# Transformer layers: token mixer, gated feed-forward, gated embedding, windowed attention

A Trainium2 kernel in raw Bass, and a series of changes to it. Each change is traced through the code, then its result is given.

The kernel writes one instruction stream per engine and orders them only with semaphores. The sync engine streams weight chunks into eight `w_raw` slots; the scalar engine copies each chunk to `w_hi`, the vector engine forms the remainder `w_lo`, and the tensor engine's progress through chunks is counted in `used`, with unit results in `acc` banks emptied under `left`. Activations reach feature layout through tensor-engine transposes into the two `tp` banks: `tp_ready` announces a half, `high` on the scalar engine raises `feat_hi`, `low` on the vector engine follows it, and `tp_left` frees the bank. The gpsimd engine builds `ident` and `flip`, loads parameters and answers reciprocal-square-root requests through `want` and `got`. The attention loop scores into the two `sp` banks and passes each round between engines with `scores`, `scored`, `smax` and `expd`.

## The inputs

The reference program's inputs, by name, type and shape:

~~~text
x: float32 [1, 256, 2048]
p: float32 [1, 1, 256, 256]
norm_mix_g: float32 [1, 2048]
w_in: float32 [1, 2048, 4096]
sgu_ln_g: float32 [1, 4, 128]
sgu_ln_b: float32 [1, 4, 128]
sgu_w: float32 [1, 4, 128, 128]
sgu_b: float32 [1, 4, 128]
sc_conv_w: float32 [1, 3, 512]
cf_conv_w: float32 [1, 31, 512]
cf_conv_b: float32 [1, 512]
cf_ln_g: float32 [1, 512]
cf_ln_b: float32 [1, 512]
pool_w: float32 [1, 4, 128, 128]
pool_scale: float32 [1, 512]
w_out: float32 [1, 2048, 2048]
norm_ffn_g: float32 [1, 2048]
w_gate: float32 [1, 2048, 5632]
w_up: float32 [1, 2048, 5632]
w_down: float32 [1, 5632, 2048]
norm_ple_g: float32 [1, 2048]
w_ple_gate: float32 [1, 2048, 2048]
w_ple_proj: float32 [1, 256, 2048]
final_norm_g: float32 [2048]
rel_bias_2: float32 [32, 32]
swa_norm_2: float32 [1, 2048]
swa_w_in_2: float32 [1, 2048, 4608]
swa_q_gain_2: float32 [1, 64]
swa_k_gain_2: float32 [1, 64]
swa_sinks_2: float32 [1, 32]
swa_w_out_2: float32 [1, 2048, 2048]
rwkv_norm_2: float32 [0, 2048]
rwkv_mix_2: float32 [0, 6, 2048]
rwkv_w_in_2: float32 [0, 4, 2048, 2048]
rwkv_w0_2: float32 [0, 2048]
rwkv_w_lora1_2: float32 [0, 2048, 96]
rwkv_w_lora2_2: float32 [0, 96, 2048]
rwkv_a0_2: float32 [0, 2048]
rwkv_a_lora1_2: float32 [0, 2048, 96]
rwkv_a_lora2_2: float32 [0, 96, 2048]
rwkv_k_k_2: float32 [0, 2048]
rwkv_k_a_2: float32 [0, 2048]
rwkv_r_k_2: float32 [0, 32, 64]
rwkv_gn_w_2: float32 [0, 2048]
rwkv_gn_b_2: float32 [0, 2048]
rwkv_w_out_2: float32 [0, 2048, 2048]
mlstm_norm_2: float32 [0, 2048]
mlstm_w_in_2: float32 [0, 2048, 8208]
mlstm_b_i_2: float32 [0, 8]
mlstm_b_f_2: float32 [0, 8]
mlstm_h_gain_2: float32 [0, 8, 256]
mlstm_w_out_2: float32 [0, 2048, 2048]
fox_norm_2: float32 [0, 2048]
fox_w_in_2: float32 [0, 2048, 8224]
fox_b_f_2: float32 [0, 32]
fox_q_gain_2: float32 [0, 64]
fox_k_gain_2: float32 [0, 64]
fox_w_out_2: float32 [0, 2048, 2048]
~~~

## The kernel

This version passes the check below. Parts that the changes do not touch are left out, as marked.

~~~python
import numpy as np
from contextlib import ExitStack
import concourse.bass as bass
import concourse.mybir as mybir
F32 = mybir.dt.float32
F32R = mybir.dt.float32r
ALU = mybir.AluOpType
ACT = mybir.ActivationFunctionType
AX = mybir.AxisListType.X
P = 128
D = 2048
S = 256
T = S // P
CW = 512
NG = D // CW
KT = D // P
CK = 2
FF = 5632
EPS = 1e-6
RAW = 8
SPL = 4
TAPS = 31
WINDOWS = (2, 4, 8, 16)
HD = 64
HG = 8
MASKED = -1e30
IN_ORDER = (6, 5, 2, 4, 3, 7, 1, 0)
U_G, U_A, U_H, U_CG, U_BG, U_D, U_V, U_U = range(8)
OUT_ROWS = (4, 6, 12, 14, 0, 2, 8, 10)
SWA_ORDER = (4, 0, 1, 2, 3, 5, 6, 7, 8)
UNITS = [(8, e) for e in "adadaaaa"]
UNITS += [(1, "a")] * 4
UNITS += [(8, "d")] * 4
FFN_UNIT = len(UNITS)
# ... lines 35 to 38 left out
PLE_UNIT = len(UNITS)
UNITS += [(8, "a")] * 4
SWA_UNIT = len(UNITS)
UNITS += [(8, "a")] * 9
SO_UNIT = len(UNITS)
UNITS += [(8, "d")] * 4
START = [sum(n for n, _ in UNITS[:u]) for u in range(len(UNITS) + 1)]
PROJ_UNIT, OUT_UNIT = 8, 12
HALVES = "dd" + "xx" * 4 + "dx" + "aa" + "aa" + "dd" + "aa" + "xx" + "dd" + "aa" + "xx"
H_VEC, H_X, H_INIT, H_HC, H_SC, H_BG, H_PZ, H_PO, H_CB, H_CN, H_OA = 0, 2, 10, 12, 14, 16, 18, 20, 22, 24, 26
H_FFN = len(HALVES)
HALVES += "xx" * 4
H_HID = len(HALVES)
HALVES += "xx" * 11
H_PLE = len(HALVES)
HALVES += "xx" * 4
H_SWA = len(HALVES)
HALVES += "xx" * 4
H_K = len(HALVES)
HALVES += "aa"
H_Q, H_PT, H_PV, H_OG = {}, {}, {}, {}
# ... lines 60 to 77 left out
ROUNDS = ((0, 0, 8, 1), (1, 0, 4, 2), (1, 4, 4, 2))
class Lap:
    def __init__(self, oct=0, a=0, d=0, h=0):
        self.oct, self.a, self.d, self.h = oct, a, d, h
    @classmethod
    def at(cls, r, j=0):
        return cls(12 * r + 2 * j, 4 * r + j, 8 * r + j, 8 * r + 2 * j)
ONCE = Lap()
# ... lines 86 to 98 left out
def pool_counts():
    return np.array([[min(t + 1, w) for w in WINDOWS for t in range(16)]], np.float32)
def build(nc, x, p, norm_mix_g, w_in, sgu_ln_g, sgu_ln_b, sgu_w, sgu_b, sc_conv_w, cf_conv_w,
# ... lines 102 to 104 left out
    def rows(w):
        return w.rearrange("l (k p) n -> p (l k) n", p=P)
# ... lines 107 to 110 left out
    with ExitStack() as ctx:
        def sb(name, shape, dt=F32):
            return ctx.enter_context(nc.sbuf_tensor(name, shape, dt))
        def bank(name):
            return ctx.enter_context(nc.psum_tensor(name, [P, 512], F32))
        def sem(name):
            return ctx.enter_context(nc.semaphore(name))
# ... lines 118 to 126 left out
        def tok(i):
            return tile[i][:].rearrange("p (t n) -> p t n", t=T)
        def feat(i):
            return tile[i][:].rearrange("p (k n) -> p k n", k=4)
# ... lines 131 to 155 left out
        V_MIX, V_FFN, V_PLE, V_FIN, V_SWA = 0, 16, 32, 48, 64
        V_CB, V_LG, V_LB, V_SC, V_PS, V_SB, V_Q, V_K = 80, 84, 88, 92, 104, 108, 112, 113
        R_X, R_SGU, R_CONF, R_FFN, R_PLE, R_FIN, R_SWA, R_K, R_Q = range(9)
# ... lines 159 to 202 left out
        def wait_left(eng, u, lap=ONCE):
            e = UNITS[u][1]
            n = sum(1 for _, o in UNITS[:u + 1] if o == e)
            eng.wait_ge(left[e], n + (lap.a if e == "a" else lap.d))
        def wait_unit(eng, u, lap=ONCE):
            eng.wait_ge(used, START[u + 1] + 8 * lap.oct)
        def taker(h):
            return "a" if HALVES[h] == "a" else "d"
        def wait_half_left(eng, h, lap=ONCE):
            n = sum(1 for i in range(h + 1) if taker(i) == taker(h))
            eng.wait_ge(tp_left[taker(h)], n + (lap.h if taker(h) == "d" else 0))
        def wait_half(eng, h, lap=ONCE):
            eng.wait_ge(tp_ready, h + 1 + lap.h)
        def hi_count(h):
            return sum(1 for i in range(h + 1) if HALVES[i] == "x")
        def half_tile(h):
            return tp[h % 2][:].rearrange("p (k n) -> p k n", k=2)
        block = ctx.enter_context(nc.Block())
        @block.sync
        def _(sp_):
            def load(s, view, k, col, lap=ONCE):
                if s >= RAW:
                    sp_.wait_ge(lo_ready, s - RAW + 1 + 8 * lap.oct)
                sp_.dma_start(w_raw[:, s % RAW], view[:, bass.ds(k, CK), bass.ds(col, CW)]).then_inc(
                    raw_in[s % RAW], 16)
            for j in range(NG):
                sp_.dma_start(resid[:, :, CW * j:CW * (j + 1)], x_v[:, :, CW * j:CW * (j + 1)]).then_inc(x_in[j], 16)
                for c in (2 * j, 2 * j + 1):
                    load(c, win_v, CK * c, CW * IN_ORDER[0])
            for u in range(1, 8):
                for c in range(8):
                    load(START[u] + c, win_v, CK * c, CW * IN_ORDER[u])
            for j in range(NG):
                load(START[PROJ_UNIT + j], wpp_v, 0, CW * j)
            for j in range(NG):
                for c in range(8):
                    load(START[OUT_UNIT + j] + c, wout_v, OUT_ROWS[c], CW * j)
            def load_pair(s, col, lap=ONCE):
                for c in range(8):
                    load(s + c, wg_v, CK * c, col, lap)
                for c in range(8):
                    load(s + 8 + c, wu_v, CK * c, col, lap)
            load_pair(START[FFN_UNIT], 0)
            with sp_.Fori(0, 2) as r:
                with sp_.Fori(0, 3) as j:
                    load_pair(START[FFN_UNIT + 2], (r * 4 + j) * CW + CW, Lap.at(r, j))
                for d in range(4):
                    for c in range(8):
                        load(START[FFN_UNIT + 8 + d] + c, wd_v, r * KT + CK * c, CW * d, Lap.at(r))
                load_pair(START[FFN_UNIT + 12], r * (4 * CW) + 4 * CW, Lap.at(r))
            base = FFN_UNIT + 26
            with sp_.Fori(0, 2) as j:
                load_pair(START[base], j * CW + 9 * CW, Lap(oct=2 * j))
            for d in range(4):
                for c in range(6):
                    load(START[base + 4 + d] + c, wd_v, 2 * KT + CK * c, CW * d)
            for j in range(NG):
                for c in range(8):
                    load(START[PLE_UNIT + j] + c, wpg_v, CK * c, CW * j)
            for j, col in enumerate(SWA_ORDER):
                for c in range(8):
                    load(START[SWA_UNIT + j] + c, swi_v, CK * c, CW * col)
            for j in range(NG):
                for c in range(8):
                    load(START[SO_UNIT + j] + c, swo_v, CK * c, CW * j)
            for j in range(NG):
                wait_left(sp_, SO_UNIT + j)
                sp_.dma_start(out_v[:, :, CW * j:CW * (j + 1)], resid[:, :, CW * j:CW * (j + 1)]).then_inc(stored, 16)
            sp_.wait_ge(stored, 16 * NG)
        vec_rows = ((V_MIX, norm_mix_g), (V_FFN, norm_ffn_g), (V_PLE, norm_ple_g), (V_SWA, swa_norm),
                    (V_CB, cf_conv_b), (V_LG, cf_ln_g), (V_LB, cf_ln_b), (V_PS, pool_scale))
        small_loads = [(tile[0][v:v + g.shape[1] // P, 0:P], g.rearrange("l (k p) -> (l k) p", p=P)) for v, g in vec_rows]
        small_loads += [
            (tile[0][V_FIN:V_FIN + KT, 0:P], final_norm_g.rearrange("(k p) -> k p", p=P)),
            (tile[0][V_SC:V_SC + 12, 0:P], sc_conv_w.rearrange("l k (c p) -> (l k c) p", p=P)),
# ... lines 278 to 280 left out
            (tile[1][0:TAPS * 4, 0:P], cf_conv_w.rearrange("l k (c p) -> (l k c) p", p=P)),
        ]
        other_loads = [
            (tile[7][:, 512:1024].rearrange("p (g n) -> p g n", g=4), pool_w.rearrange("l g c d -> c (l g) d")),
            (tile[6][:, 0:512].rearrange("p (h n) -> p h n", h=4), sgu_w.rearrange("l h t s -> t (l h) s")),
            (tile[5][:, 0:512].rearrange("p (t n) -> p t n", t=T), p.rearrange("l b (t p) n -> p (l b t) n", p=P)),
            (tile[4][0:32, 896:928], rel_bias), (tile[4][0:33, 0:384], buckets),
            (big[:, 0:512], sgu_ln_g.rearrange("l h d -> l (h d)").partition_broadcast(P)),
            (big[:, 512:1024], sgu_ln_b.rearrange("l h d -> l (h d)").partition_broadcast(P)),
            (sinks[:], swa_sinks.partition_broadcast(P)),
            (first16[:].rearrange("p g t -> p (g t)"), counts.partition_broadcast(P)),
        ]
        N_VEC, N_OTHER = 16 * len(small_loads), 16 * (len(small_loads) + len(other_loads))
        @block.gpsimd
        def _(pool):
            for dst, src in small_loads:
                pool.dma_start(dst, src).then_inc(params_in, 16)
            pool.memset(ident[:], 0.0).then_inc(consts, 1)
            pool.memset(flip[:], 0.0).then_inc(consts, 1)
            pool.memset(minus_half[:], -0.5).then_inc(consts, 1)
            pool.wait_ge(consts, 3)
            pool.memset(tile[4][32:33, 896:928], 1.0).then_inc(consts, 1)
            pool.wait_ge(consts, 4)
            pool.affine_select(out=ident[:], in_=ident[:], compare_op=ALU.not_equal, fill=1.0, base=0,
                               pattern=[[-1, P]], channel_multiplier=1).then_inc(consts, 1)
            pool.affine_select(out=flip[:], in_=flip[:], compare_op=ALU.not_equal, fill=1.0, base=1 - P,
                               pattern=[[1, P]], channel_multiplier=1).then_inc(consts, 1)
            for dst, src in other_loads:
                pool.dma_start(dst, src).then_inc(late_in, 16)
            pool.wait_ge(late_in, 16 * len(other_loads))
            causal = tile[6][:, 0:512].rearrange("p (h n) -> p h n", h=4)
            pool.affine_select(out=causal, in_=causal, compare_op=ALU.is_ge, fill=0.0, base=0,
                               pattern=[[0, 4], [-1, P]], channel_multiplier=1).then_inc(masked, 1)
            def rsqrt(k, src, n, scale):
                pool.wait_ge(want, k + 1)
                pool.tensor_scalar(eps_ms[:, k, 0:n], src, scale, EPS, ALU.mult, ALU.add).then_inc(eps_done, 1)
                pool.wait_ge(eps_done, k + 1)
                pool.tensor_tensor(rs[:, k, 0:n], eps_ms[:, k, 0:n], minus_half[:, 0:n], ALU.pow).then_inc(got, 1)
            rsqrt(R_X, ms[:, R_X, 0:T], T, 1.0 / D)
            pool.wait_ge(bias_sb, 1)
            pool.dma_start(bias_rows, tile[4][0:32, 512:896]).then_inc(bias_out, 16)
            rsqrt(R_SGU, mv[:, :, 1], 8, 1.0)
            rsqrt(R_CONF, cmv[:, :, 1], T, 1.0)
            pool.wait_ge(sgu_ready, 1)
            pool.dma_start(big[:, :], final_norm_g.rearrange("(l n) -> l n", l=1).partition_broadcast(P)).then_inc(bias_in, 16)
            for k in (R_FFN, R_PLE, R_FIN):
                rsqrt(k, ms[:, k, 0:T], T, 1.0 / D)
            rsqrt(R_SWA, ssq_x1[:], T, 1.0 / D)
            def load_bias(g):
                src = bass.AP(bias_rows.tensor, g * HG * 3 * P, [[1, P], [3 * P, HG], [1, 2 * P]])
                pool.dma_start(big[:].rearrange("p (h n) -> p h n", h=HG), src).then_inc(bias_in, 16)
            pool.wait_ge(x1_ready, 1)
            pool.wait_ge(bias_out, 16)
            load_bias(0)
            rsqrt(R_K, ms[:, R_K, 0:8], 8, 1.0 / HD)
            for g in range(4):
                rsqrt(R_Q + g, ms[:, R_Q + g, :], 16, 1.0 / HD)
                if g:
                    pool.wait_ge(scored, 3 * g)
                    load_bias(g)
        @block.scalar
        def _(act):
            def split(s, lap=ONCE):
                act.wait_ge(raw_in[s % RAW], 16 * (s // RAW + 1) + 16 * lap.oct)
                if s >= SPL:
                    act.wait_ge(used, s - SPL + 1 + 8 * lap.oct)
                act.activation(w_hi[:, s % SPL], w_raw[:, s % RAW], ACT.Copy).then_inc(hi_ready, 1)
            def take(u, dst, func, scale, lap=ONCE):
                wait_unit(act, u, lap)
                for t in range(T):
                    s_ = scale if isinstance(scale, float) else scale[:, t:t + 1]
                    last = act.activation(dst[:, t], acc[u % 2][t][:], func, scale=s_)
                last.then_inc(left["a"], 1)
            def high(h, dst, gains=None, lap=ONCE):
                for i in range(2):
                    wait_half(act, h + i, lap)
                    if gains is None:
                        last = act.activation(dst[:, 2 * i:2 * i + 2], half_tile(h + i), ACT.Copy)
                    else:
                        for k in range(2):
                            last = act.activation(dst[:, 2 * i + k], half_tile(h + i)[:, k], ACT.Copy,
                                                  scale=gains[:, 2 * i + k:2 * i + k + 1])
                    last.then_inc(feat_hi, 1)
            def copy(h, dst, scale=1.0):
                for i in range(2):
                    wait_half(act, h + i)
                    act.activation(dst[:, 512 * i:512 * (i + 1)], tp[(h + i) % 2][:], ACT.Copy,
                                   scale=scale).then_inc(tp_left["a"], 1)
            def square(row, j, junk=6):
                if row or j:
                    act.wait_ge(squares, 8 * row + 2 * j)
                for t in range(T):
                    act.activation(tok(junk)[:, t], resid[:, t, CW * j:CW * (j + 1)], ACT.Square,
                                   accum_out=ssq[:, row, t, j:j + 1]).then_inc(squares, 1)
            rx = rs[:, R_X]
            wait_half_left(act, H_VEC + 1)
            for u in range(8):
                for c in range(8):
                    s = START[u] + c
                    if u == 0 and c % 2 == 0:
                        high(H_X + c, yh[:, 2 * c:2 * c + 4], vec[:, V_MIX + 2 * c:V_MIX + 2 * c + 4])
                    split(s)
                    if u == 0 and c >= 4:
                        square(0, c - 4, junk=2)
                    if (u, c) == (1, 3):
                        act.wait_ge(got, R_X + 1)
                        take(U_G, tok(2), ACT.Sigmoid, rx)
                    if (u, c) == (1, 5):
                        wait_half(act, H_INIT + 1)
                        act.activation(hh[:, 12:14], half_tile(H_INIT + 1), ACT.Copy).then_inc(feat_hi, 1)
                        act.wait_ge(bias_psum, 1)
                        act.activation(tile[4][0:32, 512:896], sp[0][0:32, 0:384], ACT.Copy).then_inc(bias_sb, 1)
                    if (u, c) == (2, 7):
                        copy(H_HC, tile[0])
                    if (u, c) == (3, 3):
                        wait_left(act, U_A)
# ... lines 397 to 444 left out
            rf = rs[:, R_FFN]
            def pair(s, u, lap, kt=None, first=False, fresh=False):
                for c in range(16):
                    split(s + c, lap)
# ... lines 449 to 511 left out
            def exp(g, r):
                n = 3 * g + r
                _, h0, nh, nk = ROUNDS[r]
                act.wait_ge(smax, n + 1)
                sv = tile[(2, 6)[n % 2]][:].rearrange("p (h n) -> p h n", h=nh)
                for i in range(nh):
                    act.activation(sv[:, i], sv[:, i], ACT.Exp, bias=negm[:, n, i:i + 1],
                                   accum_out=ssum[:, n, i:i + 1])
                act.activation(ssink[:, n, 0:nh], ssink[:, n, 0:nh], ACT.Exp).then_inc(expd, 1)
            for v in range(9):
                for c in range(8):
# ... lines 523 to 531 left out
                    if (v, c) == (0, 7):
                        act.wait_ge(x1_ready, 5)
                        for t in range(T):
                            act.activation(wide[:, t], resid[:, t], ACT.Square,
                                           accum_out=ssq_x1[:, t:t + 1]).then_inc(squares, 1)
                    if (v, c) == (1, 3):
                        act.wait_ge(prod, 2)
                        take(SWA_UNIT, tok(0), ACT.Copy, rr)
                    if (v, c) == (1, 7):
                        act.wait_ge(kv_flipped, 1)
                        for t in range(T):
                            last = act.activation(tok(0)[:, t], sp[t][:], ACT.Copy)
                        last.then_inc(kv_ready, 1)
                    if (v, c) == (2, 5):
                        copy(H_K, tile[3])
# ... lines 547 to 552 left out
                    if c == 3 and 2 <= v <= 5:
                        take(SWA_UNIT + v - 1, tok(1), ACT.Copy, rr)
                    if c == 3 and v >= 6:
                        if v > 6:
                            act.wait_ge(og_ready, v - 6)
                        take(SWA_UNIT + v - 1, tok(1), ACT.Silu, rr)
                    if c == 3 and 3 <= v <= 6:
                        copy(H_PT[v - 3, 0], tile[7])
                    if c == 5 and 3 <= v <= 6:
                        copy(H_PT[v - 3, 1], tile[7])
                        exp(v - 3, 2)
                    if c == 6 and 2 <= v <= 5:
                        copy(H_Q[v - 2], tile[4], gqk[:, 0:1])
                    if c == 6 and v >= 6:
                        high(H_OG[v - 6], yh[:, 4 * (v - 6):4 * (v - 6) + 4])
            for j in range(NG):
                for c in range(8):
                    split(START[SO_UNIT + j] + c)
                    if (j, c) == (0, 3):
                        act.wait_ge(og_ready, 3)
                        take(SO_UNIT - 1, tok(1), ACT.Silu, rr)
                    if (j, c) == (0, 5):
                        high(H_OG[3], yh[:, 12:16])
        @block.vector
        def _(dve):
            steps = [0]
            def step(ins):
                steps[0] += 1
                ins.then_inc(vstep, 1)
                dve.wait_ge(vstep, steps[0])
            def split(s, lap=ONCE):
                dve.wait_ge(hi_ready, s + 1 + 8 * lap.oct)
                dve.tensor_tensor(w_lo[:, s % SPL], w_raw[:, s % RAW], w_hi[:, s % SPL].bitcast(F32),
                                  ALU.subtract).then_inc(lo_ready, 1)
            def low(h, dst, hi, gains=None, lap=ONCE, halves=2):
                for i in range(halves):
                    dve.wait_ge(feat_hi, hi_count(h + i) + lap.h)
                    if gains is None:
                        last = dve.tensor_tensor(dst[:, 2 * i:2 * i + 2], half_tile(h + i),
                                                 hi[:, 2 * i:2 * i + 2].bitcast(F32), ALU.subtract)
                    else:
                        for k in range(2):
                            f = 2 * i + k
                            last = dve.scalar_tensor_tensor(dst[:, f], half_tile(h + i)[:, k], gains[:, f:f + 1],
                                                            hi[:, f].bitcast(F32), ALU.mult, ALU.subtract)
                    last.then_inc(tp_left["d"], 1)
            def add_resid(u, j, lap=ONCE):
                wait_unit(dve, u, lap)
                for t in range(T):
                    cols = resid[:, t, CW * j:CW * (j + 1)]
                    last = dve.tensor_tensor(cols, acc[u % 2][t][:], cols, ALU.add)
                last.then_inc(left["d"], 1)
            def request(k, count):
                dve.wait_ge(squares, count)
                dve.tensor_reduce(ms[:, k, 0:T], ssq[:, {R_X: 0, R_FFN: 1, R_PLE: 2, R_FIN: 3}[k]], AX,
                                  ALU.add).then_inc(want, 1)
            rx = rs[:, R_X]
            for i, (dst, n) in enumerate(((vec, 114), (cw, TAPS * 4))):
                wait_half(dve, H_VEC + i)
                dve.tensor_copy(dst[:], tp[i][:, 0:n]).then_inc(tp_left["d"], 1)
            wait_half_left(dve, H_VEC + 1)
            def conv_steps(slot):
                for m in range(3 * slot, min(3 * slot + 3, 4 * TAPS)):
                    lag, f = m // 4, m % 4
                    w_ = cw[:, 4 * (TAPS - 1 - lag) + f:4 * (TAPS - 1 - lag) + f + 1]
                    src, dst = feat(0)[:, f, 0:S - lag], feat(1)[:, f, lag:S]
                    if lag == 0:
                        dve.tensor_scalar(dst, src, w_, vec[:, V_CB + f:V_CB + f + 1], ALU.mult,
                                          ALU.add).then_inc(conv, 1)
                    else:
                        dve.wait_ge(conv, m - 3)
                        dve.scalar_tensor_tensor(dst, src, w_, dst, ALU.mult, ALU.add).then_inc(conv, 1)
            for u in range(8):
                for c in range(8):
# ... lines 627 to 631 left out
                    if (u, c) == (1, 0):
                        request(R_X, 8)
                        dve.tensor_tensor(gfs[:], vec[:, V_FIN:V_FIN + KT], vec[:, V_SWA:V_SWA + KT],
                                          ALU.mult).then_inc(prod, 1)
                        dve.scalar_tensor_tensor(gqk[:], vec[:, V_Q:V_Q + 1], HD ** -0.5, vec[:, V_K:V_K + 1],
                                                 ALU.mult, ALU.mult)
                        dve.wait_ge(late_in, 16 * len(other_loads))
                        dve.reciprocal(rcount[:], first16[:])
                    if (u, c) == (1, 4):
                        wait_half(dve, H_INIT)
                        dve.tensor_copy(tile[7][:, 0:512], tp[H_INIT % 2][:]).then_inc(tp_left["d"], 1)
                    if (u, c) == (1, 5):
                        low(H_INIT + 1, hl[:, 12:14], hh[:, 12:14], halves=1)
# ... lines 645 to 673 left out
                    if (u, c) == (5, 7):
                        for i in range(2):
                            wait_half(dve, H_BG + i)
                            part = tile[5][:, 512 * i:512 * (i + 1)]
                            dve.tensor_tensor(part, part, tp[(H_BG + i) % 2][:], ALU.mult).then_inc(tp_left["d"], 1)
                    if (u, c) == (6, 1):
                        dve.wait_ge(mix_hi, 1)
# ... lines 681 to 736 left out
            for t in range(T):
                dve.tensor_scalar(tok(4)[:, t], tp[(H_CB + t) % 2][:], cmv[:, t, 0:1], rs[:, R_CONF, t:t + 1],
                                  ALU.subtract, ALU.mult).then_inc(tp_left["d"], 1)
            for j in range(NG):
                for c in range(8):
# ... lines 742 to 763 left out
            def hidden(u, lap=ONCE):
                wait_left(dve, u, lap)
                wait_unit(dve, u + 1, lap)
                for t in range(T):
                    last = dve.scalar_tensor_tensor(tok(1)[:, t], acc[(u + 1) % 2][t][:], rf[:, t:t + 1],
                                                    tok(0)[:, t], ALU.mult, ALU.mult)
                last.then_inc(left["d"], 1)
            def pair(s, lap, before, half=None, kt=None, first=False):
                for c in range(16):
                    split(s + c, lap)
                    if c == 3:
                        before()
                    if first and c == 5:
                        low(H_FFN + 6, yl[:, 12:16], yh[:, 12:16], vec[:, V_FFN + 12:V_FFN + 16])
                        request(R_FFN, 16)
                    if kt is not None and c == 5:
                        low(half, hl[:, bass.ds(kt, 4)], hh[:, bass.ds(kt, 4)], None, lap)
# ... lines 781 to 812 left out
            def add_gated(j):
                wait_left(dve, PLE_UNIT + j)
                step(dve.tensor_tensor(tok(0), tok(0), wide[:, :, CW * j:CW * (j + 1)], ALU.mult))
                cols = resid[:, :, CW * j:CW * (j + 1)]
                dve.tensor_tensor(cols, cols, tok(0), ALU.add).then_inc(x1_ready, 1)
            for j in range(NG):
                for c in range(8):
# ... lines 820 to 830 left out
            def query_stats(g):
                wait_left(dve, SWA_UNIT + 1 + g)
                step(dve.tensor_tensor(tile[5][:], tile[1][:], tile[1][:], ALU.mult))
                dve.tensor_reduce(ms[:, R_Q + g, :], tile[5][:].rearrange("p (h n) -> p h n", n=HD), AX,
                                  ALU.add).then_inc(want, 1)
            def softmax_max(g, r):
                n = 3 * g + r
                t, h0, nh, nk = ROUNDS[r]
                dve.wait_ge(scores, n + 1)
                if r == 0:
                    dve.wait_ge(got, R_Q + g + 1)
                    dve.wait_ge(bias_in, 16 * (g + 2))
                w = P * nk
                sv = tile[(2, 6)[n % 2]][:].rearrange("p (h n) -> p h n", h=nh)
                bias = big[:].rearrange("p (h n) -> p h n", h=HG)
                for i in range(nh):
                    src = sp[i % 2][:, w * (i // 2):w * (i // 2) + w]
                    h = h0 + i
                    last = dve.scalar_tensor_tensor(sv[:, i], src, rs[:, R_Q + g, 8 * t + h:8 * t + h + 1],
                                                    bias[:, h, 0:w], ALU.mult, ALU.add)
                last.then_inc(scored, 1)
                dve.wait_ge(scored, n + 1)
                step(dve.tensor_reduce(smx[:, n, 0:nh], sv, AX, ALU.max))
                snk = sinks[:, HG * g + h0:HG * g + h0 + nh]
                step(dve.tensor_tensor(smx[:, n, 0:nh], smx[:, n, 0:nh], snk, ALU.max))
                dve.tensor_scalar(negm[:, n, 0:nh], smx[:, n, 0:nh], -1.0, None, ALU.mult)
                dve.tensor_tensor(ssink[:, n, 0:nh], snk, smx[:, n, 0:nh], ALU.subtract).then_inc(smax, 1)
            def weighted(g, r):
                n = 3 * g + r
                t, h0, nh, nk = ROUNDS[r]
                dve.wait_ge(expd, n + 1)
                step(dve.tensor_tensor(rden[:, n, 0:nh], ssum[:, n, 0:nh], ssink[:, n, 0:nh], ALU.add))
                step(dve.reciprocal(rden[:, n, 0:nh], rden[:, n, 0:nh]))
                h = H_PV[g, r]
                wait_half(dve, h)
                dst = wide[:, t, CW * g + HD * h0:CW * g + HD * (h0 + nh)].rearrange("p (h n) -> p h n", n=HD)
                src = tp[h % 2][:, 0:HD * nh].rearrange("p (h n) -> p h n", n=HD)
                by = rden[:, n, 0:nh].unsqueeze(2).to_broadcast([P, nh, HD])
                dve.tensor_tensor(dst, src, by, ALU.mult).then_inc(tp_left["d"], 1)
            def gated(g):
                wait_left(dve, SWA_UNIT + 5 + g)
                cols = wide[:, :, CW * g:CW * (g + 1)]
                if g == 3:
                    wait_half_left(dve, H_PV[3, 2])
                dve.tensor_tensor(cols, cols, tok(1), ALU.mult).then_inc(og_ready, 1)
            for v in range(9):
                for c in range(8):
# ... lines 878 to 883 left out
                    if (v, c) == (0, 6):
                        dve.wait_ge(got, R_FIN + 1)
                        dve.wait_ge(bias_in, 16)
                        for t in range(T):
                            last = dve.scalar_tensor_tensor(resid[:, t], resid[:, t], rs[:, R_FIN, t:t + 1], big[:],
                                                            ALU.mult, ALU.mult)
                        last.then_inc(x1_ready, 1)
                    if (v, c) == (1, 0):
                        dve.wait_ge(squares, 34)
                        dve.engine_nop().then_inc(want, 1)
                    if (v, c) == (1, 1):
                        dve.wait_ge(got, R_SWA + 1)
                        dve.tensor_tensor(rr[:], rs[:, R_FIN, 0:T], rs[:, R_SWA, 0:T], ALU.mult).then_inc(prod, 1)
                    if (v, c) == (2, 0):
                        dve.wait_ge(kv_ready, 1)
                        kv = tok(0)[:, :, 0:256]
                        step(dve.tensor_tensor(tok(5)[:, :, 0:256], kv, kv, ALU.mult))
                        for t in range(T):
                            last = dve.tensor_reduce(ms[:, R_K, 4 * t:4 * t + 4],
                                                     tok(5)[:, t, 0:256].rearrange("p (h n) -> p h n", n=HD), AX, ALU.add)
                        last.then_inc(want, 1)
                    if (v, c) == (2, 1):
                        dve.wait_ge(got, R_K + 1)
                        for t in range(T):
                            k_ = tok(0)[:, t, 0:256].rearrange("p (h n) -> p h n", n=HD)
                            by = rs[:, R_K, 4 * t:4 * t + 4].unsqueeze(2).to_broadcast([P, 4, HD])
                            kd = tok(2)[:, t].rearrange("p (h d n) -> p h d n", h=4, d=2)
                            for d in range(2):
                                last = dve.tensor_tensor(kd[:, :, d], k_, by, ALU.mult)
                        last.then_inc(kd_ready, 1)
                    if c == 0 and 3 <= v <= 6:
                        softmax_max(v - 3, 0)
                    if c == 1 and 4 <= v <= 7:
                        weighted(v - 4, 2)
# ... lines 918 to 943 left out
        def _(pe):
# ... lines 945 to 958 left out
            def free(h, lap=ONCE):
                if h >= 2:
                    wait_half_left(pe, h - 2, lap)
            def to_features(h, src, lap=ONCE):
                for i in range(2):
                    free(h + i, lap)
                    for k in range(2):
                        for t in range(T):
                            f = 2 * i + k
                            last = pe.transpose(half_tile(h + i)[:, k, P * t:P * (t + 1)],
                                                src[:, t, P * f:P * (f + 1)], ident[:])
                    last.then_inc(tp_ready, 1)
            def blocks(h, src, n=8):
                for b in range(n):
                    i = b // 4
                    if b % 4 == 0:
                        free(h + i)
                    last = pe.transpose(tp[(h + i) % 2][:, P * (b % 4):P * (b % 4 + 1)], src(b), ident[:])
                    if b % 4 == 3:
                        last.then_inc(tp_ready, 1)
            pe.wait_ge(consts, 6)
            pe.wait_ge(params_in, 16 * len(small_loads))
            pe.transpose(tp[0][:, 0:114], tile[0][0:114, 0:P], ident[0:114, 0:114]).then_inc(tp_ready, 1)
            pe.transpose(tp[1][:, 0:124], tile[1][0:124, 0:P], ident[0:124, 0:124]).then_inc(tp_ready, 1)
            for u in range(8):
                for c in range(8):
                    if u == 0 and c % 2 == 0:
                        pe.wait_ge(x_in[c // 2], 16)
                        to_features(H_X + c, resid[:, :, CW * (c // 2):CW * (c // 2 + 1)])
                        wait_half_left(pe, H_X + c + 1)
                    chunk(START[u] + c, u, c, yh, yl)
                    if (u, c) == (1, 0):
                        pe.wait_ge(masked, 1)
                        blocks(H_INIT, lambda b: tile[6][:, P * b:P * (b + 1)], 4)
                        free(H_INIT + 1)
                        for k in range(2):
                            for t in range(T):
                                last = pe.transpose(half_tile(H_INIT + 1)[:, k, P * t:P * (t + 1)],
                                                    tok(5)[:, 0, 256 * t + P * k:256 * t + P * (k + 1)], ident[:])
                        last.then_inc(tp_ready, 1)
                        pe.matmul(sp[0][0:32, 0:384], tile[4][0:33, 896:928], tile[4][0:33, 0:384],
                                  start=True, stop=True).then_inc(bias_psum, 1)
                    if (u, c) == (2, 4):
# ... lines 1002 to 1038 left out
            for j in range(NG):
                for c in range(8):
# ... lines 1041 to 1052 left out
                    if j and c == 2:
                        wait_left(pe, u - 1)
                        to_features(H_FFN + 2 * (j - 1), resid[:, :, CW * (j - 1):CW * j])
            def pair(s, u, lap, half=None, first=False):
                for c in range(16):
                    if first and c == 6:
                        wait_half_left(pe, H_FFN + 7)
                    chunk(s + c, u + c // 8, c % 8, yh, yl, lap)
                    if first and c == 2:
                        wait_left(pe, OUT_UNIT + 3)
                        to_features(H_FFN + 6, resid[:, :, 3 * CW:])
                    if half is not None and c == 2:
                        wait_left(pe, u - 1, lap)
                        to_features(half, tok(1), lap)
# ... lines 1067 to 1100 left out
            for j in range(NG):
                for c in range(8):
# ... lines 1103 to 1111 left out
                    if j and c == 2:
                        pe.wait_ge(x1_ready, j)
                        to_features(H_SWA + 2 * (j - 1), resid[:, :, CW * (j - 1):CW * j])
            def score(g, r):
                n = 3 * g + r
                t, h0, nh, nk = ROUNDS[r]
                if n:
                    pe.wait_ge(scored, n)
                if r == 0:
                    wait_half_left(pe, H_Q[g] + 1)
                w = P * nk
                for i in range(nh):
                    h = h0 + i
                    rows_ = slice(HD * (h % 2), HD * (h % 2) + HD)
                    last = pe.matmul(sp[i % 2][:, w * (i // 2):w * (i // 2) + w],
                                     feat(4)[rows_, h // 2, P * t:P * (t + 1)], feat(3)[rows_, g, 2 * P - w:2 * P],
                                     start=True, stop=True)
                last.then_inc(scores, 1)
            def turn(g, r):
                n = 3 * g + r
                pe.wait_ge(expd, n + 1)
                blocks(H_PT[g, r], lambda b: tile[(2, 6)[n % 2]][:, P * b:P * (b + 1)])
            def weigh(g, r):
                t, h0, nh, nk = ROUNDS[r]
                wait_half_left(pe, H_PT[g, r] + 1)
                h = H_PV[g, r]
                free(h)
                for i in range(nh):
                    for k in range(nk):
                        last = pe.matmul(tp[h % 2][:, HD * i:HD * (i + 1)], tile[7][:, P * (nk * i + k):P * (nk * i + k + 1)],
                                         tok(0)[:, T - nk + k, 256 + HD * g:256 + HD * (g + 1)], start=(k == 0), stop=(k == nk - 1))
                last.then_inc(tp_ready, 1)
            for v in range(9):
                for c in range(8):
# ... lines 1146 to 1154 left out
                    if (v, c) == (1, 4):
                        wait_left(pe, SWA_UNIT)
                        for t in range(T):
                            last = pe.matmul(sp[t][:], flip[:], tok(0)[:, T - 1 - t], start=True, stop=True)
                        last.then_inc(kv_flipped, 1)
                    if (v, c) == (2, 3):
                        pe.wait_ge(kd_ready, 1)
                        to_features(H_K, tok(2))
                    if c == 0 and 4 <= v <= 7:
                        weigh(v - 4, 2)
                    if c == 1 and 3 <= v <= 6:
                        turn(v - 3, 0)
                    if c == 2 and 3 <= v <= 6:
                        weigh(v - 3, 0)
                        score(v - 3, 2)
                    if c == 3 and 3 <= v <= 6:
                        turn(v - 3, 1)
                    if c == 4 and 2 <= v <= 5:
                        wait_left(pe, u - 1)
                        to_features(H_Q[v - 2], tok(1))
                    if c == 4 and v >= 6:
                        pe.wait_ge(og_ready, v - 5)
                        g = v - 6
                        to_features(H_OG[g], wide[:, :, CW * g:CW * (g + 1)])
                    if c == 5 and 3 <= v <= 6:
                        weigh(v - 3, 1)
                    if c == 5 and 2 <= v <= 5:
                        score(v - 2, 0)
                    if c == 6 and 3 <= v <= 6:
                        turn(v - 3, 2)
                    if c == 7 and 2 <= v <= 5:
                        score(v - 2, 1)
            for j in range(NG):
                for c in range(8):
                    u = SO_UNIT + j
                    if (j, c) == (0, 0):
                        wait_half_left(pe, H_OG[2] + 1)
                    if (j, c) == (0, 6):
                        wait_half_left(pe, H_OG[3] + 1)
                    chunk(START[u] + c, u, c, yh, yl)
                    if (j, c) == (0, 3):
                        pe.wait_ge(og_ready, 4)
                        to_features(H_OG[3], wide[:, :, 3 * CW:])
_INS = ["x", "p", "norm_mix_g", "w_in", "sgu_ln_g", "sgu_ln_b", "sgu_w", "sgu_b", "sc_conv_w", "cf_conv_w",
        "cf_conv_b", "cf_ln_g", "cf_ln_b", "pool_w", "pool_scale", "w_out", "norm_ffn_g", "w_gate", "w_up",
        "w_down", "norm_ple_g", "w_ple_gate", "w_ple_proj", "final_norm_g", "rel_bias_2", "swa_norm_2",
        "swa_w_in_2", "swa_q_gain_2", "swa_k_gain_2", "swa_sinks_2", "swa_w_out_2"]
def kernel(**inputs):
    import numpy as _np
# ... lines 1204 to 1208 left out
    for name in _INS:
        a = _np.ascontiguousarray(inputs[name])
        arrays[f"in_{name}"] = a
        args.append(nc.dram_tensor(f"in_{name}", a.shape, _mybir.dt.from_np(a.dtype), kind="ExternalInput").ap())
    for name, a in (("buckets", bucket_rows()), ("counts", pool_counts())):
        arrays[f"const_{name}"] = a
        args.append(nc.dram_tensor(f"const_{name}", a.shape, _mybir.dt.float32, kind="ExternalInput").ap())
    out = nc.dram_tensor("out", (1, S, D), _mybir.dt.float32, kind="ExternalOutput").ap()
    bias_rows = nc.dram_tensor("bias_rows", (32, 3 * P), _mybir.dt.float32, kind="Internal").ap()
# ... lines 1218 to 1221 left out
~~~

## The check

Each version is built for the chip and then run in the instruction-level simulator with its race detector on. The run must end, and the outputs must be finite and agree with the reference within bounds. A version can fail by a data race (a PSUM bank conflict among them), a semaphore race, a deadlock, NaN or inf, wrong values, a read of memory that it has not written, or a refusal by the build. The simulator fills memory that was never written with NaN and refuses most reads of bytes that still belong to an earlier tile.

## Change 1, to the kernel above

~~~diff
--- before.py
+++ after.py
@@ -290,11 +290,8 @@
             (sinks[:], swa_sinks.partition_broadcast(P)),
             (first16[:].rearrange("p g t -> p (g t)"), counts.partition_broadcast(P)),
         ]
-        N_VEC, N_OTHER = 16 * len(small_loads), 16 * (len(small_loads) + len(other_loads))
         @block.gpsimd
         def _(pool):
-            for dst, src in small_loads:
-                pool.dma_start(dst, src).then_inc(params_in, 16)
             pool.memset(ident[:], 0.0).then_inc(consts, 1)
             pool.memset(flip[:], 0.0).then_inc(consts, 1)
             pool.memset(minus_half[:], -0.5).then_inc(consts, 1)
@@ -373,6 +370,8 @@
                     act.activation(tok(junk)[:, t], resid[:, t, CW * j:CW * (j + 1)], ACT.Square,
                                    accum_out=ssq[:, row, t, j:j + 1]).then_inc(squares, 1)
             rx = rs[:, R_X]
+            for dst, src in small_loads:
+                act.dma_start(dst, src).then_inc(params_in, 16)
             wait_half_left(act, H_VEC + 1)
             for u in range(8):
                 for c in range(8):
~~~

The change issues the `small_loads` DMAs from the scalar engine's queue instead of the gpsimd queue and deletes the line that defines `N_VEC` and `N_OTHER`. Two things are to be checked: whether every reader of the loaded rows in `tile[0]` and `tile[1]` waits for the full `params_in` count, and whether the scalar engine issues these loads ahead of any wait that depends on them.

`pe.wait_ge(params_in, 16 * len(small_loads))` stands ahead of the two transposes that read `tile[0][0:114, 0:P]` and `tile[1][0:124, 0:P]`. The moved loop walks the same list, and each load carries `.then_inc(params_in, 16)`, so the awaited total needs the full 16 of every load. The Trainium skill's page "DMA: Bandwidth & Descriptors" takes the full 16 as proof that a load's data has landed. The vector engine's copies into `vec` and `cw` sit behind `wait_half(dve, H_VEC + i)`, hence behind those transposes. Every printed reader is covered.

The loop is placed before `wait_half_left(act, H_VEC + 1)`. That wait needs two `tp_left["d"]` increments, from the copies of the two transposes, which need `params_in`. With the loads issued first, the chain runs one way: loads, transposes, copies, scalar wait. On gpsimd, three memsets still precede `pool.wait_ge(consts, 3)`, and `other_loads` counts in `late_in`. The printed waits spell out `len(small_loads)` and `len(other_loads)`, so the deleted names carry no order.

Verdict: it passes the check.

Result: the version passed the check.

## Change 2, to the kernel above

~~~diff
--- before.py
+++ after.py
@@ -215,8 +215,14 @@
             eng.wait_ge(tp_ready, h + 1 + lap.h)
         def hi_count(h):
             return sum(1 for i in range(h + 1) if HALVES[i] == "x")
+        def bank_of(h):
+            return (sp if h in (H_X + 2, H_X + 3, H_X + 6, H_X + 7) else tp)[h % 2]
+        def before(h):
+            if h in (H_X + 2, H_X + 3):
+                return None
+            return h - 4 if H_X + 4 <= h <= H_X + 9 else h - 2
         def half_tile(h):
-            return tp[h % 2][:].rearrange("p (k n) -> p k n", k=2)
+            return bank_of(h)[:].rearrange("p (k n) -> p k n", k=2)
         block = ctx.enter_context(nc.Block())
         @block.sync
         def _(sp_):
~~~

The change makes `half_tile` return `sp` banks instead of `tp` banks for four of the `H_X` halves and defines a helper `before`. Two things are to be checked: whether the writer and all readers of each `H_X` half address the same bank, and whether the waits in `free` and `wait_half_left` cover the previous use of each `tp` and `sp` bank before it is rewritten.

`to_features`, `high` and `low` all address a half through `half_tile(h + i)`, which now calls `bank_of`. With `H_X` = 2, halves 2 and 3 sit in `tp`, 4 and 5 in `sp`, 6 and 7 in `tp`, 8 and 9 in `sp`, each at index `h % 2`. The lines that name `tp[...]` directly serve `H_VEC`, `H_INIT` and later halves, none of them in the tuple. Writer and readers of each `H_X` half meet in one bank.

After each pair of transposes in unit 0 the tensor engine runs `wait_half_left(pe, H_X + c + 1)`. It counts `tp_left["d"]`, raised by `low`, and `low` starts only once `feat_hi` shows that `high` is done. So both readers have left a pair before the next pair is written, in whichever bank. `free` asks for `h - 2`, a count that includes every older half, so it also covers the tenant four halves back. The first printed other use of `sp`, the bias matmul at `(1, 0)`, follows the wait for half 9. `before` at this level is never called; `pair` has its own parameter of that name.

Verdict: it passes the check.

Result: the version passed the check.

## Change 3, to the kernel above

~~~diff
--- before.py
+++ after.py
@@ -381,7 +381,7 @@
                         high(H_X + c, yh[:, 2 * c:2 * c + 4], vec[:, V_MIX + 2 * c:V_MIX + 2 * c + 4])
                     split(s)
                     if u == 0 and c >= 4:
-                        square(0, c - 4, junk=2)
+                        square(0, c - 4)
                     if (u, c) == (1, 3):
                         act.wait_ge(got, R_X + 1)
                         take(U_G, tok(2), ACT.Sigmoid, rx)
~~~

The change drops `junk=2` from the first `square` calls, so their discarded elementwise output goes to `tile[6]` instead of `tile[2]`. Two things are to be checked: whether the writes of `square` to `tile[6]` are ordered against the `sgu_w` load and the `affine_select` there, and whether `blocks(H_INIT, ...)` reads the masked `sgu_w` from `tile[6][:, 0:512]`.

The second entry of `other_loads` writes `sgu_w` to `tile[6][:, 0:512]` and counts in `late_in`; gpsimd waits for all of `late_in`, masks the columns with `affine_select` and raises `masked`. On the scalar engine `square(0, 0)` runs at `(0, 4)` with the default `junk=6`. Its `t` = 0 activation writes `tok(6)[:, 0]`, the same 512 columns. For `row` = 0 and `j` = 0 the test `if row or j:` is false, so it waits for nothing. The waits ahead of it count `tp_left`, `tp_ready`, `raw_in` and `used`; the tensor engine's start needs `consts` and `params_in`, and the instructions that raise `consts` to 6 all stand ahead of these loads on gpsimd. None of these covers `late_in`. The load's write and the square's write to the same bytes are unordered, which is a data race.

`blocks(H_INIT, ...)` at `(1, 0)` reads `P * b` for `b` = 0 to 3, all 512 columns, after `pe.wait_ge(masked, 1)`. That count says the mask was applied, not whose data it was applied to. Squares of `resid` can stand there in place of `sgu_w`.

Verdict: it fails with a data race.

Result: the version failed with a data race.

~~~text
RaceCondition: Single-core race (core 0)
WRITE(tile6) without proper synchronization with prior op WRITE(tile6) that updates late_in to 32, but this WRITE only waited on late_in >= 0. The prior op is SDMA packets on SWDGE queue 0 (qPoolDynamic) engines 0,1,2,3,4,5,6,7,8,9,10,11,12,13,14,15 (#17 on engine 0).
Prior Instruction I-1247 :  PL DMACopy out=[dt.float32@tile6_set:[[1024, 128], [128, 4], [1, 128]]] in=[dt.float32@in_sgu_w_set:[[128, 128], [16384, 4], [1, 128]]] queue=qPoolDynamic mode=Copy oob_is_err=True cce_op=AluOpType.bypass single_packet=False ant_dge_precooked=False  update:S[late_in]+=16
[cut]
~~~
